# A change to a kernel

A Trainium2 kernel in raw Bass for eight cores. Each change is traced through the code before it is run; then its result is given, and at the end why.

## The inputs

From the reference program:

~~~python
D_MODEL = 2048
BATCH = 4
SEQ = 2048
DEPTH = 1
HEAD_DIM = 128
N_Q_HEADS = 8
N_KV_HEADS = 2
Q_PER_KV = N_Q_HEADS // N_KV_HEADS
ATTN_WIDTH = N_Q_HEADS * HEAD_DIM
KV_WIDTH = N_KV_HEADS * HEAD_DIM
FOURIER_GROUPS = 8
FOURIER_GROUP_DIM = 128
FOURIER_WIDTH = FOURIER_GROUPS * FOURIER_GROUP_DIM
MIX_WIDTH = ATTN_WIDTH + FOURIER_WIDTH
IN_WIDTH = ATTN_WIDTH + 2 * KV_WIDTH + FOURIER_WIDTH
Q_BLOCK = 128
GRID_W = 64
ROPE_THETA = 10000.0
ROPE_PAIRS = HEAD_DIM // 4
D_FF = 5632
CONV_WIDTH = 3
EPS = 1e-6
kernel_name = "hybrid_attn_fourier_convffn_encoder"
def setup_inputs(seed: int = 0) -> dict:
    key = jax.random.key(seed)
    ks = jax.random.split(key, 16)
    f32 = jnp.float32
    def nrm(k, shape, fan_in):
        return jax.random.normal(k, shape, f32) * (fan_in ** -0.5)
    def gain(k, shape):
        return 1.0 + 0.02 * jax.random.normal(k, shape, f32)
    return {
        "x": jax.random.normal(ks[0], (BATCH, SEQ, D_MODEL), f32),
        "norm1_g": gain(ks[1], (DEPTH, D_MODEL)),
        "w_in": nrm(ks[2], (DEPTH, D_MODEL, IN_WIDTH), D_MODEL),
        "q_norm_g": gain(ks[3], (DEPTH, HEAD_DIM)),
        "k_norm_g": gain(ks[4], (DEPTH, HEAD_DIM)),
        "w_fmix": nrm(ks[5], (DEPTH, FOURIER_GROUPS, FOURIER_GROUP_DIM, FOURIER_GROUP_DIM), FOURIER_GROUP_DIM),
        "attn_out_g": gain(ks[6], (DEPTH, ATTN_WIDTH)),
        "fourier_out_g": gain(ks[7], (DEPTH, FOURIER_WIDTH)),
        "w_out": nrm(ks[8], (DEPTH, MIX_WIDTH, D_MODEL), MIX_WIDTH),
        "norm2_g": gain(ks[9], (DEPTH, D_MODEL)),
        "w_up": nrm(ks[10], (DEPTH, D_MODEL, 2 * D_FF), D_MODEL),
        "conv_w": nrm(ks[11], (DEPTH, CONV_WIDTH, 2 * D_FF), CONV_WIDTH),
        "conv_b": 0.01 * jax.random.normal(ks[12], (DEPTH, 2 * D_FF), f32),
        "w_down": nrm(ks[13], (DEPTH, D_FF, D_MODEL), D_FF),
        "final_g": gain(ks[14], (D_MODEL,)),
    }
~~~

## The kernel

This version passes the check below. Parts that the changes do not touch are left out, as marked.

~~~python
import collections
from contextlib import ExitStack
import numpy as np
import ml_dtypes
import concourse.bass as bass
import concourse.mybir as mybir
from concourse.bass_utils import run_bass_kernel_spmd
F32 = mybir.dt.float32
BF16 = mybir.dt.bfloat16
F8 = mybir.dt.float8e4
AF = mybir.ActivationFunctionType
ALU = mybir.AluOpType
AX = mybir.AxisListType
D = 2048
S = 2048
T = 1024
NOWN = T + 2
NF = 257
UT = T + 4
HD = 128
NH = 8
DFF = 5632
NCH = DFF // 128
EPS = 1e-6
BLOCKS = [(0, 4), (4, 8), (12, 8), (20, 8), (28, 8), (36, 8)]
SCALE = 1.0 / float(np.sqrt(HD))
RT_HD = 1.0 / float(np.sqrt(HD))
RT_1024 = 1.0 / float(np.sqrt(1024))
NST = 4
WK_AT = [0, 1, 2, 4, 6, 8, 10, 12, 14, 16]
WV_AT = [0, 2, 4, 8, 12, 16]
POSTS = [("k", t, 0) for t in range(8)] + [("q", t, 0) for t in range(9)]
# ... lines 33 to 35 left out
ROPE_ROWS = [t if kind == "k" else (t if t < 8 else 16) for kind, t, _ in POSTS]
RING = [("post", p) for p in range(4, 17)] + [("f", t) for t in range(8)]
RING += [("post", p) for p in range(17, 34)] + [("fold", i) for i in range(16)]
RING_OF = {what: n for n, what in enumerate(RING)}
TILES_BEFORE = 12
F_EVICTS_BEFORE = 5
def ring_bank(n):
    return 2 + (4 + n) % 5
def tile_value(what):
    return TILES_BEFORE + RING_OF[what] + 1
OTH_AFTER = {("post", 9): (0,), ("post", 10): (1,), ("post", 11): (2,), ("post", 12): (3, 4), ("post", 13): (5,),
             ("post", 14): (6, 7), ("post", 15): (8,), ("post", 16): (9,), ("f", 0): (10,), ("f", 1): (11,),
             ("f", 2): (12, 13), ("f", 3): (14,), ("f", 4): (15,), ("f", 5): (16,)}
TAILS_AFTER = {("post", 4): (0, 1), ("f", 0): (14,), ("f", 1): (15,), ("f", 2): (16,), ("fold", 0): (31, 32),
# ... lines 50 to 52 left out
LAG = 2
NPAIR = 128
Z_UNITS = [(g, a, par) for g in (4, 5, 6, 7, 0, 1, 2, 3) for a in range(2) for par in range(2)]
OT = [4, 5, 6, 0, 1, 2, 3, 7]
NEARLY = 4
FNB = [0, 0, 0, 0, 1, 2, 0, 1]
PVB = [((4, 5, 6)[2 * n % 3], (4, 5, 6)[(2 * n + 1) % 3]) if n < 9 else (4, 5) for n in range(16)]
def _fill_plan():
    units = [("z", u, i) for u in range(32) for i in range(2)]
    second = [("at", tl, i) for tl in range(4) for i in range(2)]
    halo = [[("hs", i) for i in range(4)], [("hp", i) for i in range(8)], [("ht", 0)] + [("hf", j) for j in range(4)],
            [("hss", 0), ("nop", 0), ("nop", 1), ("nop", 2)]]
    for i in range(NEARLY):
        second += [("oe", i, j) for j in range(4)] + halo[i] + [("ot", i, h) for h in range(2)]
    at = {p: [] for p in range(NPAIR + LAG)}
    queue = collections.deque(units)
    later = collections.defaultdict(list)
    sixth = set()
    for p in range(NPAIR + LAG):
        if p == 73:
            queue.extend(second)
        if p >= 75:
            sixth.add(p)
        if queue:
            at[p].append(queue.popleft())
            if p < 2:
                at[p].append(queue.popleft())
        for item in at[p]:
            if item[0] == "oe" and item[2] == 3:
                later[p + 2].append(("root", item[1]))
                later[p + 3].append(("norm", item[1]))
        if p >= LAG and (p - LAG) % 8 == 7 and (p - LAG) // 8 < 15:
            later[p + 2].append(("squares", (p - LAG) // 8))
    assert not queue
    users = []
    user_of = {}
    for p in range(NPAIR + LAG):
        for item in at[p]:
            kind = item[0]
            if kind == "nop":
                continue
            begins = {"z": item[-1] == 0, "at": item[-1] == 0, "ot": item[-1] == 0, "oe": item[-1] % 2 == 0,
                      "hs": item[-1] == 0, "hp": item[-1] == 0, "ht": True, "hf": item[-1] == 0, "hss": True}[kind]
            if begins:
                banks = (6, 7) if p in sixth else (7,)
                users.append((item, banks[len(users) % len(banks)]))
            user_of[item] = len(users) - 1
    return at, later, users, user_of
FILL_AT, LATER_AT, FILL_USERS, FILL_USER = _fill_plan()
LAST_USERS = [("ot", 4), ("late", 0), ("late", 3), ("ot", 5), ("late", 2), ("ot", 6), ("late", 1), ("ot", 7)]
for _w in LAST_USERS:
    FILL_USER[_w] = len(FILL_USERS)
    FILL_USERS.append((_w, (6, 7)[len(FILL_USERS) % 2]))
def _by_act(item):
    return item[0] == "hs" or (item[0] == "z" and Z_UNITS[item[1]][:2] == (4, 0))
FILL_FREED = []
_n_act = _n_dve = 0
for _item, _bank in FILL_USERS:
    if _by_act(_item):
        _n_act += 1
        FILL_FREED.append(("act", _n_act))
    else:
        _n_dve += 1
        FILL_FREED.append(("dve", _n_dve))
def fill_before(user):
    bank = FILL_USERS[user][1]
    for w in range(user - 1, -1, -1):
        if FILL_USERS[w][1] == bank:
            return w
    return None
def fill_freed_dve(what):
    who, value = FILL_FREED[FILL_USER[what]]
    assert who == "dve"
    return value
def head_before(n, u):
    for m in range(n - 1, -1, -1):
        for v in (1, 0):
            if PVB[m][v] == PVB[n][u]:
                return 2 * m + v + 1
    return 0
PW = [(0, 342), (342, 342), (684, 342)]
W0_TILES = [(4, (2,)), (5, (3,)), (6, (2,)), (0, (2, 3)), (1, (0,)), (2, (1,)), (3, (2,)), (7, (4, 5))]
W0_ADDS = {4: (1,), 5: (2,), 6: (3,), 0: (4, 5), 1: (6,), 2: (7,), 3: (8,), 7: (9, 10)}
N_W0 = 10
W_UNITS = [(dc, wi) for cbk, wi in ((1, 0), (1, 1), (1, 2), (2, 0), (3, 0), (2, 1), (3, 1), (2, 2), (3, 2))
           for dc in range(4 * cbk, 4 * cbk + 4)]
W_ADD = {unit: N_W0 + m + 1 for m, unit in enumerate(W_UNITS)}
BACKLOG = [(dc, wi) for wi in range(3) for dc in range(4)]
def _wout_plan():
    sums, squares, parts = [], [], []
    waiting, todo = [], []
    for m, (dc, wi) in enumerate(W_UNITS):
        now = []
        if len(waiting) > (1 if dc > 12 else 0):
            now.append(waiting.pop(0))
            if now[0][0] == 15:
                todo += [(now[0][1], k) for k in range(16)]
        sums.append(now)
        if dc < 12:
            squares.append(([BACKLOG[m]] if m < 12 else []) + [(dc, wi)])
        else:
            squares.append([])
            waiting.append((dc, wi))
        parts.append(todo[:3])
        del todo[:3]
    assert waiting == [(14, 2), (15, 2)] and not todo
    return sums, squares, parts
W_SUMS, W_SQUARES, W_PARTS = _wout_plan()
SQF_ORDER = [u for us in W_SQUARES for u in us]
SQF_AT = {u: i for i, u in enumerate(SQF_ORDER)}
SQF_RING = {}
for _u in SQF_ORDER:
    if _u[0]:
        SQF_RING[_u] = len(SQF_RING)
U2_VALUE = {(0, k): k + 1 for k in range(16)}
U2_VALUE.update({(1, k): 17 + k for k in range(16)})
U2_VALUE["edges"] = 34
U2_VALUE.update({(2, k): 35 + k for k in range(16)})
PRODUCTS = ("m1", "m6", "m7", "m5", "m2", "m3", "m4")
QUADS = ("11", "12", "21", "22")
NPLAIN = 2
TAPS = [QUADS] * NPLAIN + [("22", "11", "12", "21")] * (NCH - NPLAIN)
def product_value(c, name):
    if c < NPLAIN:
        return 4 * c + QUADS.index(name) + 1
    return 4 * NPLAIN + 7 * (c - NPLAIN) + PRODUCTS.index(name) + 1
N_SUMS = {"S2": 4, "S4": 5, "S3": 6}
def nth(c):
    return c - NPLAIN + 1
def tap_value(c, quad):
    return 4 * c + TAPS[c].index(quad) + 1
def conv_value(c, quad):
    return 8 * c + 2 * TAPS[c].index(quad) + 2
def sum_value(c, quad):
    return 3 * (c - NPLAIN) + ("22", "12", "21").index(quad) + 1
N_DOWN = 32 * (len(BLOCKS) - 1)
DOWN_PLACES = (0, 2, 4, 5, 3)
def _down_plan():
    plan = {c: [] for c in range(NCH)}
    n = 0
    for b in range(1, len(BLOCKS)):
        c0, size = BLOCKS[b]
        counts = [4] * size if b < len(BLOCKS) - 1 else [5, 5, 5, 5, 5, 5, 2]
        for i, count in enumerate(counts):
            for place in sorted(DOWN_PLACES[:count]):
                plan[c0 + 1 + i].append((place, n))
                n += 1
    assert n == N_DOWN
    return plan
DOWN_PLAN = _down_plan()
def down_at(c, place):
    return [n for p, n in DOWN_PLAN[c] if p == place]
def down_loads_at(c):
    return [n // 4 + 1 for _, n in DOWN_PLAN[c] if n % 4 == 0 and 2 <= n // 4 + 1 < N_DOWN // 4]
def down_col(load):
    c0, n = BLOCKS[load // 8]
    return c0 * 2048 + (load % 8) * n * 256
def last_col(q):
    return BLOCKS[-1][0] * 2048 + q * BLOCKS[-1][1] * 512
def act_slot(c):
    return c % 16
FIN_W = ((0, 512), (512, 320), (832, 192))
FIN_RING = (6, 7, 0, 1, 2, 3)
Y_AFTER = (2, 2, 3, 3, 3, 3, 2, 0)
def own_map(col0):
    if col0 < 512:
        return [(0, 128, 512 + col0, 1)]
    if col0 == 512:
        return [(0, 1, 0, 1), (1, 127, 511, -1)]
    return [(0, 128, 1024 - col0, -1)]
def z_first(t):
    return (128 * (t - 4), 1) if t >= 4 else (1 + 128 * (3 - t), 2)
class Mark:
    def __init__(self, sem):
        self.sem = sem
        self.n = 0
    def up(self):
        self.n += 1
        return self.n
def build_program():
    nc = bass.Bass("TRN2", target_bir_lowering=False)
    def dram(name, shape, dt=F32, kind="ExternalInput"):
        return nc.dram_tensor(name, list(shape), dt, kind=kind).ap()
    x_d = dram("xT_nat", [128, 16 * NOWN])
    xo_d = dram("xT_own", [128, 16 * NOWN])
    xr_d = dram("xT_oth", [128, 16 * 1024])
    rope_d = dram("rope", [S + 128, 256])
    dft_d = dram("dft", [128, 4 * 4 * NF], BF16)
    rk_d = dram("dftrow", [1, NF], BF16)
    ccs_d = dram("ccs", [128, 256], BF16)
    ident_d = dram("ident", [128, 128], BF16)
    g1_d = dram("g1T", [128, 16])
    hm_d = dram("hmask", [128, 2])
    g2_d = dram("g2T", [128, 16])
    gF_d = dram("gFT", [128, 16])
    ga_d = dram("gaT", [128, 8])
    gf_d = dram("gfT", [128, 8])
    gq_d = dram("gq2", [256])
    gk_d = dram("gk2", [256])
    cw_d = dram("cw", [128, 88 * 3])
    cb_d = dram("cb", [128, 88])
    wf_d = dram("wf", [128, 1024])
    win_d = dram("win", [128, 5 * 8192])
    wout_d = dram("wout", [128, 4 * 8192])
    wup_d = dram("wup", [128, 22 * 8192])
    wdn_d = dram("wdn", [128, 44 * 2048])
    y_d = dram("y", [128, 16 * T], F32, kind="ExternalOutput")
    yT = y_d.rearrange("p (k t) -> p k t", t=T)
    ARENA_BYTES = 212480
    es = ExitStack()
    with es:
        arena = es.enter_context(nc.sbuf_tensor("arena", [128, ARENA_BYTES // 4], F32))
        psum = es.enter_context(nc.psum_tensor("psum", [128, 4096], F32))
        def sem(name):
            return es.enter_context(nc.semaphore(name))
        def at(off, nbytes, dtype=F32, shape=None, **dims):
            ap = arena[:, off // 4:(off + nbytes + 3) // 4]
            if dtype != F32:
                ap = ap.bitcast(dtype)
            return ap.rearrange(shape, **dims) if shape else ap
        def ps(bank, n=512, off=0):
            return psum[:, bank * 512 + off:bank * 512 + off + n]
        def ps_bf(bank):
            return psum[:, bank * 512:(bank + 1) * 512].bitcast(BF16)
        def ps2(bank):
            return psum[:, bank * 512:(bank + 2) * 512]
        R_SLOT, R_F, R_Q, R_MIX, R_A, R_C = 0, 49152, 81920, 114944, 147840, 207744
        slots = [at(R_SLOT + i * 16384, 16384, BF16) for i in range(3)]
        slots_kc = [s_.rearrange("p (k c) -> p k c", c=512) for s_ in slots]
        ident = at(R_C, 256, BF16)
        cw = at(R_C + 256, 1056)
        cb = at(R_C + 1312, 352)
        stat = at(R_C + 1664, 512)
        epsc = at(R_C + 2176, 4)
        junkq = at(R_C + 2184, 1024, F8)
        ones = at(R_C + 3208, 256, BF16)
# ... lines 289 to 315 left out
        CSF = at(R_A, 32 * NF, BF16)
# ... lines 317 to 319 left out
        AB = at(R_A + 16384, 6144, BF16, "p (g a d) -> p g a d", a=3, d=128)
# ... lines 321 to 324 left out
        ZT = at(R_SLOT, 64 * NF, BF16, "p (a g t) -> p a g t", a=2, g=8)
        mixT = at(R_MIX, 32832, BF16, "p (k t) -> p k t", t=1026)
        PT = [at(o + i * 2048, 2048, BF16) for i in range(4)]
# ... lines 328 to 360 left out
        def group(g):
            return psum[:, 1024 * g:1024 * g + 1024].rearrange("p (s c) -> p s c", c=512)[:, :, 0:258]
        def quad_src(c, quad):
            if c < NPLAIN:
                return group(QUADS.index(quad))
            return {"11": group(0), "12": m1s[c % 2], "21": u2s, "22": ws}[quad]
        def quad_dst(quad):
            return (gate if quad[1] == "1" else value)[:, int(quad[0]) - 1].rearrange("p (s c) -> p s c", c=256)
        def quad_channel(c, quad):
            return c if quad[1] == "1" else NCH + c
# ... lines 371 to 376 left out
        def post_src(p):
            kind, t, _ = POSTS[p]
            bank = 2 + p if p < 4 else ring_bank(RING_OF[("post", p)])
            return bank, (128 if t < 8 or kind == "k" else 2), (2 if kind == "k" else 4)
        def post_ss(p):
            return stat[:, (p % 8) * 8:(p % 8) * 8 + 4], stat[:, (p % 8) * 8 + 4:(p % 8) * 8 + 8]
        def post_value(p):
            return 9 + p if p < 4 else tile_value(("post", p))
        def post_col(p):
            kind, t, _ = POSTS[p]
            return t if kind == "q" or t < 8 else 8 + t
        def fold_col(what):
            return f_hi if what else f_lo
# ... lines 390 to 403 left out
        s_s, s_pv, s_z, s_om = (sem(n_) for n_ in ("s_s", "s_pv", "s_z", "s_om"))
        s_w0, s_wu, s_smm, s_m, s_dn = (sem(n_) for n_ in ("s_w0", "s_wu", "s_smm", "s_m", "s_dn"))
        s_fd, s_fs, s_fm = (sem(n_) for n_ in ("s_fd", "s_fs", "s_fm"))
        s_sq, s_r1, s_fev, s_r, s_tail = (sem(n_) for n_ in ("s_sq", "s_r1", "s_fev", "s_r", "s_tail"))
        s_foc, s_abe, s_exp, s_zA = (sem(n_) for n_ in ("s_foc", "s_abe", "s_exp", "s_zA"))
        s_afin, s_eroot, s_fnm, s_hroot = (sem(n_) for n_ in ("s_afin", "s_eroot", "s_fnm", "s_hroot"))
        s_sqf, s_sqb, s_rT, s_m1, s_ct, s_sg = (sem(n_) for n_ in ("s_sqf", "s_sqb", "s_rT", "s_m1", "s_ct", "s_sg"))
# ... lines 411 to 423 left out
        def _(e):
# ... lines 425 to 506 left out
            def oth_sums(k):
                e.wait_ge(s_sq, 16 + k + 1)
                for t in range(8):
                    m = e.matmul(ps(7, 1, 16 + t), xsq[k % 4][:, t * 128:(t + 1) * 128], onec,
                                 start=k == 0 and t == 0, stop=k == 15, skip_group_check=True)
                m.then_inc(s_xst, 1)
# ... lines 513 to 571 left out
            def fill_bank(user):
                w = fill_before(user)
                if w is None:
                    if FILL_USERS[user][1] == 7:
                        e.wait_ge(s_abe, 4)
                    else:
                        e.wait_ge(s_on, 18)
                elif FILL_FREED[w][0] == "act":
                    e.wait_ge(s_zA, FILL_FREED[w][1])
                else:
                    e.wait_ge(s_zD, FILL_FREED[w][1])
            def fold_part(par, a, t, g):
                return fold_col(par)[:, 4 * a + t, g * 128:(g + 1) * 128]
# ... lines 585 to 607 left out
            def turn_part(src, user, i):
                if i == 0:
                    fill_bank(user)
                pb = ps_bf(FILL_USERS[user][1])
                for h in range(4 * i, 4 * i + 4):
                    m = e.transpose(pb[:, h * 128:(h + 1) * 128], src[:, h * 128:(h + 1) * 128], ident)
                if i == 1:
                    m.then_inc(s_z, 1)
            def spectrum(out, t, g):
                i0, st = z_first(t)
                for a in range(2):
                    m = e.matmul(out, ZT[:, a, g, i0:i0 + 128], AB[:, g, a * st, :], start=a == 0, stop=a == 1)
                return m
            def halo_scores(i, b):
                for u in range(8 * i, 8 * i + 8):
                    kv, sc = u // 16, u % 16
                    c = u * 8
                    m = e.matmul(ps(b)[:, c:c + 8].rearrange("p (h t) -> p h t", t=2),
                                 kT[:, kv, sc * 128:(sc + 1) * 128], qT[:, 4 * kv:4 * kv + 4, 1024:1026], start=True,
                                 stop=True)
                return m
            def halo_values(i, b):
                for u in range(4 * i, 4 * i + 4):
                    kv, sc = u // 16, u % 16
                    m = e.matmul(ps(b)[0:8, kv * 129:(kv + 1) * 129], PTh[:, u * 8:u * 8 + 8], Vaug[:, sc, kv, 0:129],
                                 start=sc == 0, stop=sc == 15)
                return m
            def halo_spectrum(j, b):
                pv = ps(b, 16).rearrange("p (h t) -> p h t", t=2)
                tok = j // 2
                i, comps = ((513, (0, 2)), (512, (0, 1)))[tok]
                for g in range(4 * (j % 2), 4 * (j % 2) + 4):
                    for a, cmp_ in enumerate(comps):
                        m = e.matmul(pv[:, g, tok:tok + 1], AB[:, g, cmp_, :], ZT[:, a, g, i:i + 1], start=a == 0,
                                     stop=a == 1)
                return m
# ... lines 644 to 697 left out
            def out_tile(i, bank):
                for g in range(8):
                    m = spectrum(ps(bank + g // 4)[:, (g % 4) * 128:(g % 4 + 1) * 128], OT[i], g)
                m.then_inc(s_om, 1)
# ... lines 702 to 710 left out
            def first_block(t):
                banks = dict(W0_TILES)[t]
                edge = t in (0, 7)
                c0, n = (1 + t * 128 if t else 0), (129 if edge else 128)
                w = slots_kc[2]
                for i in range(4):
                    out = ps(banks[i // 2], n, (i % 2) * 129) if edge else ps(banks[0], n, i * 128)
                    for fc in range(16):
                        m = e.matmul(out, w[:, fc, i * 128:(i + 1) * 128], mixT[:, fc, c0:c0 + n], start=fc == 0,
                                     stop=fc == 15)
                    if i == 3 or (edge and i == 1):
                        m.then_inc(s_w0, 1)
            def last_turn(what, src):
                user = FILL_USER[what]
                turn_part(src, user, 0)
                turn_part(src, user, 1)
# ... lines 727 to 766 left out
            def norm_sum(dc, wi):
                c0, n = PW[wi]
                b = 6 + wi % 2
                q = 4 * wi + dc - 12
                if dc == 12:
                    e.wait_ge(s_accb, wi + 1)
                    e.matmul(ps(b, n), ones, accb[:, c0:c0 + n], start=True, stop=False)
                e.wait_ge(s_sqb, q + 1)
                e.matmul(ps(b, n), ones, sqb3[q % 3][:, 0:n], start=False, stop=dc == 15).then_inc(s_smm, 1)
# ... lines 776 to 791 left out
            def first_quad(quad, half):
# ... lines 793 to 805 left out
                if half == 1:
                    m.then_inc(s_m, 1)
            e.wait_ge(d_up[0], 16)
            e.wait_ge(s_wh, N_W0 + len(W_UNITS))
# ... lines 810 to 817 left out
            first_quad("22", 1)
            for c in range(1, NPLAIN):
                e.wait_ge(d_up[c % 2], 16 * (c // 2 + 1))
                for quad in QUADS:
                    i, j = int(quad[0]) - 1, int(quad[1]) - 1
                    e.wait_ge(s_cv, conv_value(c - 1, quad))
                    for k in range(16):
                        for h in range(2):
                            c0 = 514 * i + 256 * h
                            m = e.matmul(group(QUADS.index(quad))[:, h, :], up_w[c % 2][:, 2 * (k // 8) + j, k % 8, :],
                                         u2T[:, k, c0:c0 + 258], start=k == 0, stop=k == 15, skip_group_check=True)
                    m.then_inc(s_m, 1)
            def product(g, tokens, weights, first, last):
                for k in range(8):
                    for h in range(2):
                        m = e.matmul(group(g)[:, h, :], weights[:, k, :], tokens[:, k, 256 * h:256 * h + 258],
                                     start=first and k == 0, stop=last and k == 7, skip_group_check=True)
                m.then_inc(s_m, 1)
            def down_tile(n):
                load = n // 4
# ... lines 838 to 849 left out
                m.then_inc(s_dn, 1)
            for c in range(NPLAIN, NCH):
                w = up_w[c % 2]
                e.wait_ge(d_up[c % 2], 16 * (c // 2 + 1))
                e.wait_ge(s_cv, conv_value(c - 1, "11"))
                product(0, u_a[0][0], w[:, 0], True, False)
                for n in down_at(c, 0):
                    down_tile(n)
                if c == NPLAIN:
                    e.wait_ge(s_ts, N_SUMS["S2"])
                    e.wait_ge(s_cv, conv_value(c - 1, "12"))
# ... lines 861 to 863 left out
                product(1, S2, T2, True, False)
                if c == NPLAIN:
                    e.wait_ge(s_ts, N_SUMS["S3"])
                    e.wait_ge(s_cv, conv_value(c - 1, "21"))
# ... lines 868 to 879 left out
                for n in down_at(c, 4):
                    down_tile(n)
                if c == NPLAIN:
                    e.wait_ge(s_ts, N_SUMS["S4"])
                e.wait_ge(s_quad, sum_value(c, "22"))
# ... lines 885 to 891 left out
            def last_mms(out, dc, t0, n, j0, j1):
                for j in range(j0, j1):
                    m = e.matmul(out, last_w[dc // 4][:, j, (dc % 4) * 128:(dc % 4 + 1) * 128],
                                 actT[:, act_slot(cbase + j), t0:t0 + n], start=j == 0, stop=j == nch - 1)
                return m
# ... lines 897 to 912 left out
            def last_sum(wv, j):
                if wv == 1:
                    e.wait_ge(s_fb, j + 1)
                    e.matmul(ps(5, 320), ones, sqb[j % 4][:, 0:320], start=j == 0, stop=j == 15).then_inc(s_fm, 1)
                    return
                if j % 2 == 0:
                    e.wait_ge(s_fb, 16 + j // 2 + 1)
                e.matmul(ps(4, 192), ones, sqb[(j // 2) % 4][:, (j % 2) * 192:(j % 2 + 1) * 192], start=j == 0,
                         stop=j == 15).then_inc(s_fm, 1)
# ... lines 922 to 944 left out
        def _(e):
# ... lines 946 to 950 left out
            def square_own(k):
                e.wait_ge(d_stg[k % 4], 16 * (k // 4 + 1))
                if k < 4:
                    e.wait_ge(s_const, 5 + k)
                else:
                    e.wait_ge(s_xst, k - 3)
                e.activation(xsq[k % 4][:, 0:NOWN], stg[k % 4], AF.Square).then_inc(s_sq, 1)
            def square_oth(k):
                e.wait_ge(d_stg[k % 4], 16 * (k // 4 + 5))
                e.wait_ge(s_xst, 16 + k - 3)
                e.activation(xsq[k % 4][:, 0:1024], stg[k % 4][:, 0:1024], AF.Square).then_inc(s_sq, 1)
            def first_norm(c0, c1, i):
                e.wait_ge(s_v1, 2 * i + 1)
                e.activation(r1[:, c0:c1], v1e[:, c0:c1], AF.Ln).then_inc(s_astep, 1)
                e.wait_ge(s_astep, step.up())
                e.activation(r1[:, c0:c1], r1[:, c0:c1], AF.Exp, scale=-0.5).then_inc(s_r1, 1)
# ... lines 967 to 998 left out
            def tail(j):
                kind, t, hb = POSTS[j]
                _, rows, heads = post_src(j)
                dst = kT[:, :, t * 128:(t + 1) * 128] if kind == "k" else \
                    qT[:, 4 * hb:4 * hb + 4, t * 128:t * 128 + rows]
                e.wait_ge(s_trn, j + 1)
                e.activation(dst, ps_bf(j % 2)[:, 0:heads * 128].rearrange("p (h t) -> p h t", t=128)[:, :, 0:rows],
                             AF.Copy).then_inc(s_tail, 1)
# ... lines 1007 to 1034 left out
            def root_of(dst, src, done):
                e.activation(dst, src, AF.Ln, bias=epsc).then_inc(s_astep, 1)
                e.wait_ge(s_astep, step.up())
                e.activation(dst, dst, AF.Exp, scale=-0.5).then_inc(done, 1)
            def attention_root(k):
                e.wait_ge(s_ssum, k + 1)
                root_of(stat[:, 76 + 8 * k:80 + 8 * k], stat[:, 72 + 8 * k:76 + 8 * k], s_afin)
            def out_norm(i):
                pout = ps2(0 if i % 2 == 0 else 4)
                c = 106 + 2 * (i - 4)
                e.wait_ge(s_om, i - 3)
                e.activation(junkq, pout, AF.Square, accum_out=stat[:, c:c + 1], saturate=False,
                             scale=RT_1024).then_inc(s_astep, 1)
                e.wait_ge(s_astep, step.up())
                e.activation(stat[:, c + 1:c + 2], stat[:, c:c + 1], AF.Ln, bias=epsc).then_inc(s_astep, 1)
                e.wait_ge(s_astep, step.up())
                e.activation(stat[:, c + 1:c + 2], stat[:, c + 1:c + 2], AF.Exp, scale=-0.5).then_inc(s_astep, 1)
                e.wait_ge(s_astep, step.up())
                e.activation(f_n[FNB[i]], pout, AF.Identity, scale=stat[:, c + 1:c + 2]).then_inc(s_fnm, 1)
# ... lines 1054 to 1081 left out
            def norm_root(wi):
                c0, n = PW[wi]
                e.wait_ge(s_smm, 4 * wi + 4)
                e.activation(rT[:, c0:c0 + n], ps(6 + wi % 2, n), AF.Ln, bias=epsc, scale=1.0 / D).then_inc(s_astep, 1)
                e.wait_ge(s_astep, step.up())
                e.activation(rT[:, c0:c0 + n], rT[:, c0:c0 + n], AF.Exp, scale=-0.5).then_inc(s_rT, 1)
# ... lines 1088 to 1112 left out
            def tap(c, quad):
                ch = quad_channel(c, quad)
                if c:
                    e.wait_ge(s_act, 2 * (c - 1) + int(quad[0]))
                e.activation(quad_dst(quad), quad_src(c, quad)[:, :, 1:257], AF.Identity, bias=cb[:, ch:ch + 1],
                             scale=cw[:, 3 * ch + 1:3 * ch + 2]).then_inc(s_ct, 1)
            def silu(c, quad):
                e.wait_ge(s_cv, conv_value(c, quad))
                e.activation(quad_dst(quad), quad_dst(quad), AF.Silu).then_inc(s_sg, 1)
            e.wait_ge(d_small, 80)
            for c in range(NPLAIN):
                for i in "12":
                    for quad in (i + "1", i + "2"):
                        e.wait_ge(s_m, product_value(c, quad))
                        tap(c, quad)
                    if (c, i) != (NPLAIN - 1, "2"):
                        silu(c, i + "1")
            for c in range(NPLAIN, NCH):
                if c > NPLAIN:
                    silu(c - 1, "11")
                    e.wait_ge(s_quad, sum_value(c - 1, "21"))
                    tap(c - 1, "21")
                e.wait_ge(s_m, product_value(c, "m1"))
                if c > NPLAIN + 1:
                    e.wait_ge(s_cv, conv_value(c - 2, "12"))
                e.activation(m1s[c % 2], group(0), AF.Copy).then_inc(s_m1, 1)
                silu(c - 1, "21")
                e.wait_ge(s_quad, sum_value(c, "22"))
                tap(c, "22")
                e.wait_ge(s_m, product_value(c, "m2"))
                tap(c, "11")
                e.wait_ge(s_quad, sum_value(c, "12"))
# ... lines 1145 to 1150 left out
            def final_root(wv, bank):
                n = FIN_W[wv][1]
                e.activation(rd[wv][:, 0:n], ps(bank, n), AF.Ln, bias=epsc, scale=1.0 / D).then_inc(s_astep, 1)
                e.wait_ge(s_astep, step.up())
                e.activation(rd[wv][:, 0:n], rd[wv][:, 0:n], AF.Exp, scale=-0.5).then_inc(s_rd, 1)
# ... lines 1156 to 1182 left out
        def _(e):
# ... lines 1184 to 1190 left out
            def gain(own, k):
                e.wait_ge(d_stg[k % 4], 16 * (k // 4 + (1 if own else 5)))
                if own:
                    e.tensor_scalar(uO[:, k, :], stg[k % 4], g1T[:, k:k + 1], None, ALU.mult).then_inc(s_xcv, 1)
                else:
                    e.tensor_scalar(uR[:, k, :], stg[k % 4][:, 0:1024], g1T[:, k:k + 1], None,
                                    ALU.mult).then_inc(s_xcv, 1)
            def first_norm(c0, c1, i):
                e.wait_ge(s_xst, 16 * (i + 1))
                e.tensor_scalar(v1e[:, c0:c1], ps(7, c1 - c0, c0), 1.0 / D, EPS, ALU.mult, ALU.add).then_inc(s_v1, 1)
                e.wait_ge(s_r1, i + 1)
                e.tensor_scalar(v1e[:, c0:c1], v1e[:, c0:c1], EPS, None, ALU.mult).then_inc(s_v1, 1)
# ... lines 1203 to 1270 left out
            def turned_heads(pv, col0):
                for p0, n, m0, st in own_map(col0):
                    md = mixT[:, 0:8, m0 + 1:m0 + 1 + n] if st > 0 else mixT[:, 0:8, m0 + 1:m0 + 1 - n:-1]
                    m = e.tensor_tensor(md, pv[:, :, p0:p0 + n], gaT.unsqueeze(2).to_broadcast([128, 8, n]), ALU.mult)
                m.then_inc(s_zD, 1)
            def turned_spectrum(pv, t):
                c0 = 1 + t * 128
                md = mixT[:, 8:16, c0:c0 + 128] if t >= 4 else mixT[:, 8:16, c0 + 127:c0 - 1:-1]
                e.tensor_tensor(md, pv, gfT.unsqueeze(2).to_broadcast([128, 8, 128]), ALU.mult).then_inc(s_zD, 1)
# ... lines 1280 to 1330 left out
            def head_done(n):
                h = n % 8
                for u in range(2):
                    pv = ps(PVB[n][u], 258).rearrange("p (t c) -> p t c", c=129)
                    c = 64 + (n % 2) * 4 + 2 * u
                    e.wait_ge(s_pv, 2 * n + u + 1)
                    e.reciprocal(stat[:, c:c + 2].unsqueeze(2), pv[:, :, 128:129]).then_inc(s_vstep, 1)
                    e.wait_ge(s_vstep, step.up())
                    e.tensor_tensor(O_sb[:, 2 * u:2 * u + 2, h, :], pv[:, :, 0:128],
                                    stat[:, c:c + 2].unsqueeze(2).to_broadcast([128, 2, 128]), ALU.mult).then_inc(s_on, 1)
            def head_squares(n):
                h = n % 8
                e.wait_ge(s_on, 2 * n + 2)
                e.scalar_tensor_tensor(sqa.rearrange("p (t c) -> p t c", t=4), O_sb[:, :, h, :], 1.0 / 1024.0,
                                       O_sb[:, :, h, :], ALU.mult, ALU.mult).then_inc(s_vstep, 1)
                e.wait_ge(s_vstep, step.up())
                e.tensor_reduce(ssh[:, :, h], sqa.rearrange("p (t c) -> p t c", t=4), AX.X, ALU.add).then_inc(s_sqr, 1)
            def attention_norm(k):
                e.wait_ge(s_sqr, 8 * k + 8)
                e.tensor_reduce(stat[:, 72 + 8 * k:76 + 8 * k], ssh, AX.X, ALU.add).then_inc(s_ssum, 1)
                e.wait_ge(s_afin, k + 1)
                for tl in range(4):
                    e.tensor_scalar(a_tm[tl], O_sb[:, tl, :, :].rearrange("p h c -> p (h c)"),
                                    stat[:, 76 + 8 * k + tl:77 + 8 * k + tl], None, ALU.mult).then_inc(s_atm, 1)
# ... lines 1355 to 1369 left out
            def first_add(t):
                banks = dict(W0_TILES)[t]
                edge = t in (0, 7)
                c0, n = (1 + t * 128 if t else 0), (129 if edge else 128)
                for i, value in enumerate(W0_ADDS[t]):
                    a, b = (2 * i, 2 * i + 2) if edge else (0, 4)
                    hv = hT[:, a:b, c0:c0 + n]
                    e.wait_ge(s_w0, value)
                    e.tensor_tensor(hv, ps(banks[i], (b - a) * n).rearrange("p (d t) -> p d t", t=n), hv,
                                    ALU.add).then_inc(s_wh, 1)
            def last_heads(tl):
                user = FILL_USER[("late", tl)]
                e.wait_ge(s_z, user + 1)
                turned_heads(ps_bf(FILL_USERS[user][1]).rearrange("p (h t) -> p h t", t=128), 512 + tl * 128)
            def last_spectrum(i):
                user = FILL_USER[("ot", i)]
                e.wait_ge(s_z, user + 1)
                turned_spectrum(ps_bf(FILL_USERS[user][1]).rearrange("p (h t) -> p h t", t=128), OT[i])
# ... lines 1388 to 1396 left out
                    m = e.scalar_tensor_tensor(mixT[:, 8 * k:8 * k + 8, 1025 * tok], ohT[:, k, :, tok],
                                               stat[:, 102 + 2 * k + tok:103 + 2 * k + tok], gfT if k else gaT, ALU.mult,
                                               ALU.mult)
            m.then_inc(s_hf, 1)
            first_add(6)
            last_heads(0)
            last_heads(3)
            last_spectrum(5)
            first_add(0)
            last_heads(2)
            last_spectrum(6)
            first_add(1)
            last_heads(1)
            last_spectrum(7)
            first_add(2)
            first_add(3)
            first_add(7)
            def norm_part(wi, k):
                c0, n = PW[wi]
                dst, src, r_ = u2T[:, k, c0:c0 + n], hT[:, k, c0:c0 + n], rT[:, c0:c0 + n]
                if wi == 1:
                    dst = u2T[:, k, c0:c0 + 346].rearrange("p (s c) -> p s c", c=173)[:, :, 0:171]
                    src, r_ = src.rearrange("p (s c) -> p s c", c=171), r_.rearrange("p (s c) -> p s c", c=171)
                elif wi == 2:
                    dst = u2T[:, k, c0 + 2:c0 + 2 + n]
                if k == 0:
                    e.wait_ge(s_rT, wi + 1)
                elif k == 15:
                    e.wait_ge(s_wh, W_ADD[(15, wi)])
                e.scalar_tensor_tensor(dst, src, g2T[:, k:k + 1], r_, ALU.mult, ALU.mult).then_inc(s_u2, 1)
                if (wi, k) == (1, 15):
                    e.wait_ge(s_u2, U2_VALUE[(1, 15)])
                    for to, at_ in ((513, 515), (514, 512)):
                        e.tensor_scalar(u2T[:, :, to:to + 1], u2T[:, :, at_:at_ + 1], hm[:, 1:2], None,
                                        ALU.mult).then_inc(s_u2, 1)
            e.wait_ge(d_small, 80)
            for m_, (dc, wi) in enumerate(W_UNITS):
                c0, n = PW[wi]
                hv = hT[:, dc, c0:c0 + n]
                if dc == 12:
                    e.wait_ge(s_acc, SQF_RING[(11, wi)] + 1)
                    e.tensor_copy(accb[:, c0:c0 + n], acc[:, c0:c0 + n]).then_inc(s_accb, 1)
                e.wait_ge(s_wu, m_ + 1)
                if wi == 0:
                    e.wait_ge(d_hx[dc], 16)
                e.tensor_tensor(hv, ps(m_ % 4, n), hv, ALU.add).then_inc(s_wh, 1)
                for d_, w_ in W_SQUARES[m_]:
                    if d_ == 0:
                        continue
                    s0, n_ = PW[w_]
                    i = SQF_RING[(d_, w_)]
                    if i:
                        e.wait_ge(s_acc, i)
                    e.wait_ge(s_sqf, i + 1)
                    e.tensor_tensor(acc[:, s0:s0 + n_], acc[:, s0:s0 + n_], sqf[i % 2][:, 0:n_],
                                    ALU.add).then_inc(s_acc, 1)
                for part in W_PARTS[m_]:
                    norm_part(*part)
            def weight_sums(c):
                w = up_w[c % 2]
                e.wait_ge(d_up[c % 2], 16 * (c // 2 + 1))
                if c > NPLAIN:
                    e.wait_ge(s_m, product_value(c - 1, "m5"))
                e.tensor_tensor(T1, w[:, 1], w[:, 0], ALU.subtract).then_inc(s_tv, 1)
                e.wait_ge(s_tv, 2 * nth(c) - 1)
                e.tensor_tensor(T2, w[:, 3], T1, ALU.subtract).then_inc(s_tv, 1)
                e.tensor_tensor(w[:, 1], w[:, 3], w[:, 1], ALU.subtract).then_inc(s_tp, 1)
            def fourth_sum(c):
                if c > NPLAIN:
                    e.wait_ge(s_m, product_value(c - 1, "m4"))
                e.wait_ge(s_tv, 2 * nth(c))
                e.tensor_tensor(T4, up_w[c % 2][:, 2], T2, ALU.subtract).then_inc(s_tp, 1)
            def token_sum(name, c0, c1):
                a11, a12, a21, a22 = (u_a[i][j][:, :, c0:c1] for i in range(2) for j in range(2))
                s1, s2, s4 = (t_[:, :, c0:c1] for t_ in (S1, S2, S4))
                out, a, b, op = {"S1": (s1, a21, a22, ALU.add), "S2": (s2, s1, a11, ALU.subtract),
                                 "S4": (s4, a12, s2, ALU.subtract), "S3": (a21, a11, a21, ALU.subtract)}[name]
                e.tensor_tensor(out, a, b, op).then_inc(s_ts, 1)
            e.wait_ge(s_u2, U2_VALUE["edges"])
            token_sum("S1", 0, 172)
            e.wait_ge(s_ts, 1)
            token_sum("S2", 0, 172)
            for k in range(16):
                norm_part(2, k)
            def conv(c, quad):
                ch = quad_channel(c, quad)
                src, dst = quad_src(c, quad), quad_dst(quad)
                e.wait_ge(s_ct, tap_value(c, quad))
                e.scalar_tensor_tensor(dst, src[:, :, 0:256], cw[:, 3 * ch:3 * ch + 1], dst, ALU.mult,
                                       ALU.add).then_inc(s_cv, 1)
                e.wait_ge(s_cv, conv_value(c, quad) - 1)
                e.scalar_tensor_tensor(dst, src[:, :, 2:258], cw[:, 3 * ch + 2:3 * ch + 3], dst, ALU.mult,
                                       ALU.add).then_inc(s_cv, 1)
            def gated(c, i):
                e.wait_ge(s_cv, conv_value(c, f"{i + 1}2"))
                e.wait_ge(s_sg, 2 * c + i + 1)
                e.tensor_tensor(actT[:, act_slot(c), 512 * i:512 * i + 512], value[:, i], gate[:, i],
                                ALU.mult).then_inc(s_act, 1)
            def down_adds(c, place):
                for n in down_at(c, place):
                    hv = hT[:, (n // 2) % 16, 1 + 512 * (n % 2):513 + 512 * (n % 2)]
                    e.wait_ge(s_dn, n + 1)
                    e.tensor_tensor(hv, ps(6 + n % 2), hv, ALU.add).then_inc(s_dh, 1)
            conv(0, "11")
            conv(0, "12")
            e.wait_ge(s_u2, U2_VALUE[(2, 15)])
            token_sum("S1", 172, 514)
            e.wait_ge(s_ts, 3)
            token_sum("S2", 172, 514)
            gated(0, 0)
            conv(0, "21")
            conv(0, "22")
            e.wait_ge(s_ts, N_SUMS["S2"])
            token_sum("S4", 0, 514)
            gated(0, 1)
            conv(1, "11")
            conv(1, "12")
            weight_sums(NPLAIN)
            gated(1, 0)
            e.wait_ge(s_m, product_value(1, "22"))
            token_sum("S3", 0, 514)
            conv(1, "21")
            conv(1, "22")
            for c in range(NPLAIN, NCH):
                if c > NPLAIN:
                    e.wait_ge(s_m, product_value(c - 1, "m4"))
                    e.tensor_tensor(u2s, group(2), u2s, ALU.add).then_inc(s_quad, 1)
                    conv(c - 1, "12")
                    gated(c - 1, 0)
                    down_adds(c - 1, 5)
                    conv(c - 1, "21")
                down_adds(c, 0)
                e.wait_ge(s_m, product_value(c, "m6"))
                e.wait_ge(s_m1, nth(c))
                if c > NPLAIN:
                    e.wait_ge(s_cv, conv_value(c - 1, "21"))
                e.tensor_tensor(u2s, group(1), m1s[c % 2], ALU.add).then_inc(s_u2s, 1)
                gated(c - 1, 1)
                e.wait_ge(s_m, product_value(c, "m7"))
                e.tensor_tensor(ws, group(2), m1s[c % 2], ALU.add).then_inc(s_ws, 1)
                fourth_sum(c)
                down_adds(c, 2)
                e.wait_ge(s_m, product_value(c, "m5"))
                e.wait_ge(s_ws, nth(c))
                e.tensor_tensor(ws, group(1), ws, ALU.add).then_inc(s_quad, 1)
                down_adds(c, 3)
                conv(c, "22")
                conv(c, "11")
                down_adds(c, 4)
                e.wait_ge(s_m, product_value(c, "m3"))
                e.tensor_tensor(m1s[c % 2], group(1), m1s[c % 2], ALU.add).then_inc(s_quad, 1)
                if c + 1 < NCH:
                    weight_sums(c + 1)
            c = NCH - 1
            e.wait_ge(s_m, product_value(c, "m4"))
            e.tensor_tensor(u2s, group(2), u2s, ALU.add).then_inc(s_quad, 1)
            conv(c, "12")
            gated(c, 0)
            conv(c, "21")
            gated(c, 1)
            def last_add(m_, dc0, dc1, t0, n):
                hv = hT[:, dc0:dc1, 1 + t0:1 + t0 + n]
                e.wait_ge(s_fd, m_ + 1)
                e.tensor_tensor(hv, ps(FIN_RING[m_ % 6], (dc1 - dc0) * n).rearrange("p (d t) -> p d t", t=n), hv,
                                ALU.add).then_inc(s_fh, 1)
            def square_sum(j):
                if j >= 2:
                    e.wait_ge(s_fa, j - 1)
                e.wait_ge(s_fq, j + 1)
                e.tensor_tensor(accd if j < 15 else accdb, accd, sqd[j % 3], ALU.add).then_inc(s_fa, 1)
            def scale_out(dc, wv):
                t0, n = FIN_W[wv]
                hv = hT[:, dc, 1 + t0:1 + t0 + n]
                if dc == 0:
                    e.wait_ge(s_rd, wv + 1)
                if wv == 1:
                    e.wait_ge(s_fh, 16 + dc + 1)
                e.scalar_tensor_tensor(hv, hv, gFT[:, dc:dc + 1], rd[wv][:, 0:n], ALU.mult, ALU.mult).then_inc(s_y, 1)
            for dc in range(16):
                last_add(dc, dc, dc + 1, 0, 512)
                if dc >= 2:
                    square_sum(dc - 1)
            square_sum(15)
            for dc in range(16):
                last_add(16 + dc, dc, dc + 1, 512, 320)
                if dc >= 2:
                    scale_out(dc - 2, 0)
            out = 14
            for gi in range(8):
                last_add(32 + gi, 2 * gi, 2 * gi + 2, 832, 192)
                for _ in range(Y_AFTER[gi]):
                    scale_out(out % 16, out // 16)
                    out += 1
            for a in range(0, 16, 4):
                if a == 0:
                    e.wait_ge(s_rd, 3)
                e.wait_ge(s_fh, 32 + a // 2 + 2)
                e.tensor_tensor(hT[:, a:a + 4, 833:1025], hg[:, a:a + 4, :],
                                rd[2][:, 0:192].unsqueeze(1).to_broadcast([128, 4, 192]), ALU.mult).then_inc(s_y, 1)
        @block.gpsimd
        def _(e):
            def weights(dst, src, done):
                e.dma_start(out=dst, in_=src, max_dma_last_dim=8192).then_inc(done, 16)
            def piece(blk, slot, a, b, done):
                weights(slots[slot][:, a * 512:b * 512], win_d[:, blk * 8192 + a * 512:blk * 8192 + b * 512], done)
            for i in range(9):
                if i >= 4:
                    e.wait_ge(s_xcv, WK_AT[i] - 4)
                piece(3, 0, WK_AT[i], WK_AT[i + 1], d_wk[i])
            e.wait_ge(s_xcv, 15)
            for i in range(5):
                piece(2, 1, WV_AT[i], WV_AT[i + 1], d_wv[i])
            def table(r):
                if r == 0:
                    e.wait_ge(d_gk, 16)
                elif r == 8:
                    e.wait_ge(d_gq, 16)
                e.wait_ge(d_rope[r % 4], 16 * (r // 4 + 1))
                e.tensor_tensor(ropet[r % 4], ropet[r % 4], gq_bc if POSTS[r][0] == "q" else gk_bc,
                                ALU.mult).then_inc(s_rpm, 1)
            for r in range(4):
                table(r)
            weights(slots[2], win_d[:, 0:8192], d_win0)
            e.wait_ge(s_tile, 8)
            weights(slots[0], win_d[:, 4 * 8192:5 * 8192], d_win4)
            for r in range(4, 20):
                table(r)
            e.wait_ge(s_tile, tile_value(("post", 16)))
            weights(slots[2], win_d[:, 8192:2 * 8192], d_win1)
            for r in range(20, 34):
                table(r)
            e.wait_ge(s_tile, tile_value(("post", 33)))
            weights(slots[2], win_d[:, 3 * 8192:4 * 8192], d_win3)
            e.dma_start(out=wfb, in_=wf_d).then_inc(d_wf, 16)
            e.wait_ge(s_tile, tile_value(("fold", 15)))
            weights(slots[2], wout_d[:, 0:8192], d_wo0)
            e.wait_ge(s_z, 32)
            weights(wx, wout_d[:, 8192:2 * 8192], d_wx)
# ... lines 1635 to 1637 left out
            def up_load(c):
                weights(up_w[c % 2].rearrange("p q k c -> p (q k c)"), wup_d[:, c * 4096:(c + 1) * 4096], d_up[c % 2])
            def down_load(load):
                n = BLOCKS[load // 8][1] * 256
                weights(down_w[load % 2].rearrange("p j c -> p (j c)")[:, 0:n],
                        wdn_d[:, down_col(load):down_col(load) + n], d_dn[load % 2])
            def last_load(q):
                weights(last_w[q].rearrange("p j c -> p (j c)"), wdn_d[:, last_col(q):last_col(q) + 4096], d_last[q])
# ... lines 1646 to 1650 left out
            down_load(1)
            for c in range(NPLAIN):
                e.wait_ge(s_m, product_value(c, "22"))
                up_load(c + 2)
            for c in range(NPLAIN, NCH):
                for load in down_loads_at(c):
                    e.wait_ge(s_dn, 4 * (load - 1))
                    down_load(load)
                if c + 1 == NCH:
                    e.wait_ge(s_dn, N_DOWN)
                    last_load(1)
                e.wait_ge(s_m, product_value(c, "m3"))
                e.wait_ge(s_tp, 2 * nth(c))
                if c + 2 < NCH:
                    up_load(c + 2)
                else:
                    last_load(0 if c + 2 == NCH else 2)
            e.wait_ge(s_m, product_value(NCH - 1, "m4"))
            last_load(3)
        @block.sync
# ... lines 1671 to 1679 left out
            def rope(r):
                if r >= 4:
                    e.wait_ge(s_rot, r - 3)
                row = ROPE_ROWS[r] * 128
                e.dma_start(out=ropet[r % 4], in_=rope_d[row:row + 128, :]).then_inc(d_rope[r % 4], 16)
            def other(k):
                e.wait_ge(s_sq, 13 + k)
                e.wait_ge(s_xcv, 13 + k)
                e.dma_start(out=stg[k % 4][:, 0:1024], in_=xr_d[:, k * 1024:(k + 1) * 1024]).then_inc(d_stg[k % 4], 16)
# ... lines 1689 to 1712 left out
            def residual(dc):
                e.dma_start(out=hT[:, dc, :], in_=x_d[:, dc * NOWN:(dc + 1) * NOWN]).then_inc(d_hx[dc], 16)
# ... lines 1715 to 1721 left out
            def result(dc0, dc1, wv):
                t0, n = FIN_W[wv]
                e.dma_start(out=yT[:, dc0:dc1, t0:t0 + n],
                            in_=hT[:, dc0:dc1, 1 + t0:1 + t0 + n]).then_inc(d_y[(dc0 // 2) % 4], 16)
# ... lines 1726 to 1735 left out
def _token_order(half):
    base = half * T
    j = np.arange(512)
    own = np.arange(-512, 512)
    mir = np.concatenate([j, np.where(j == 0, -512, -j)])
    oth = np.concatenate([1024 + j, np.where(j == 0, 512, 1024 - j)])
    halo = np.array([-513, 512])
    tok = lambda i: (i + base) % S
    return tok(own), tok(mir), tok(oth), tok(halo)
# ... lines 1745 to 1772 left out
def _channel_dft():
    c = np.arange(128)
    ang = 2.0 * np.pi * ((c[:, None] * c[None, :]) % 128) / 128.0
    cc = np.cos(ang) / np.sqrt(128.0)
    ns = -np.sin(ang) / np.sqrt(128.0)
    return np.concatenate([cc, ns], axis=1).astype(ml_dtypes.bfloat16)
def _with_swap(g):
    g = np.asarray(g, np.float32)[0]
    return np.concatenate([g, g.reshape(2, 2, 32)[:, ::-1, :].reshape(128)])
def _tile_rows(w, ncols_blk):
    K, N = w.shape
    nk = K // 128
    nb = N // ncols_blk
    a = w.reshape(nk, 128, nb, ncols_blk).transpose(1, 2, 0, 3)
    return np.ascontiguousarray(a).reshape(128, nb * nk * ncols_blk)
def prep_inputs(x, norm1_g, w_in, q_norm_g, k_norm_g, w_fmix, attn_out_g, fourier_out_g, w_out, norm2_g,
# ... lines 1789 to 1824 left out
    for c in range(8):
# ... lines 1826 to 1834 left out
        m["hmask"] = np.tile(np.array([[1 - half, half]], f32), (128, 1))
# ... lines 1836 to 1841 left out
_NC_CACHE = {}
def kernel(**inputs):
    in_maps = prep_inputs(**inputs)
    if "nc" not in _NC_CACHE:
        _NC_CACHE["nc"] = build_program()
    nc = _NC_CACHE["nc"]
    res = run_bass_kernel_spmd(nc, in_maps, core_ids=list(range(8)))
    out = np.empty((4, S, D), dtype=np.float32)
    for c in range(8):
        b, half = c // 2, c % 2
        y = np.asarray(res.results[c]["y"], dtype=np.float32)
        out[b, _token_order(half)[0]] = y.reshape(128, 16, T).transpose(2, 1, 0).reshape(T, D)
    return out
~~~

## The check

Each version is built for the chip and then run in the instruction-level simulator with its race detector on. The run must end, and the outputs must be finite and agree with the reference within bounds. A version can fail by a data race, a semaphore race, a deadlock, NaN or inf, wrong values, a read of memory that it has not written, or a refusal by the build. The simulator fills memory that was never written with NaN and refuses most reads of bytes that still belong to an earlier tile.

## Change 1, to the kernel above

~~~diff
--- before.py
+++ after.py
@@ -170,7 +170,7 @@
 U2_VALUE.update({(2, k): 35 + k for k in range(16)})
 PRODUCTS = ("m1", "m6", "m7", "m5", "m2", "m3", "m4")
 QUADS = ("11", "12", "21", "22")
-NPLAIN = 2
+NPLAIN = 4
 TAPS = [QUADS] * NPLAIN + [("22", "11", "12", "21")] * (NCH - NPLAIN)
 def product_value(c, name):
     if c < NPLAIN:
@@ -1509,14 +1509,22 @@
             e.wait_ge(s_ts, N_SUMS["S2"])
             token_sum("S4", 0, 514)
             gated(0, 1)
-            conv(1, "11")
-            conv(1, "12")
+            for c in range(1, NPLAIN - 1):
+                conv(c, "11")
+                conv(c, "12")
+                gated(c, 0)
+                conv(c, "21")
+                conv(c, "22")
+                gated(c, 1)
+            c = NPLAIN - 1
+            conv(c, "11")
+            conv(c, "12")
             weight_sums(NPLAIN)
-            gated(1, 0)
-            e.wait_ge(s_m, product_value(1, "22"))
+            gated(c, 0)
+            e.wait_ge(s_m, product_value(c, "22"))
             token_sum("S3", 0, 514)
-            conv(1, "21")
-            conv(1, "22")
+            conv(c, "21")
+            conv(c, "22")
             for c in range(NPLAIN, NCH):
                 if c > NPLAIN:
                     e.wait_ge(s_m, product_value(c - 1, "m4"))
~~~

### Trace

1. The diff by hunk.
 - `NPLAIN = 4`: alters `TAPS`, `product_value`, `nth`, `sum_value`, `quad_src`, and every loop over `range(NPLAIN)` or `range(NPLAIN, NCH)` on PE, ACT, DVE and GpSimd. It touches `s_m`, `s_ct`, `s_cv`, `s_tv`, `s_tp`, `s_quad`, `s_m1`, `d_up`, `up_w` and PSUM groups 0 to 3.
 - The vector hunk: adds a loop over chunks 1 and 2 (`conv` and `gated`), and turns the constant chunk 1 into `c = NPLAIN - 1` = 3 for the convs, `gated(c, 0)` and the wait before `token_sum("S3", ...)`.

2. Constants. `product_value(c, "22")` is 4, 8, 12, 16 for chunks 0 to 3. `product_value(4, "m1")` is 16+0+1 = 17, and "m4" of chunk 4 is 23. On PE, chunk 0 goes through `first_quad`, whose body is partly left out. The loop `for c in range(1, NPLAIN)` increments `s_m` once per quad for chunks 1, 2, 3: 12 increments, so 16 in all provided chunk 0 gives 4, as its `half == 1` increments and the value table have it. Each `product` adds one; seven per later chunk fits the table.

3. Up weights. Does each chunk meet its own load? GpSimd runs `for c in range(NPLAIN)` with `e.wait_ge(s_m, product_value(c, "22"))`, then `up_load(c + 2)`: loads 2, 3, 4, 5 at `s_m` 4, 8, 12, 16. The main loop then starts at c = 4 with `up_load(6)`, so no load is skipped or doubled. PE waits `16 * (c // 2 + 1)`: chunk 2 waits `d_up[0]` >= 32, chunk 3 waits `d_up[1]` >= 32, chunk 4 waits `d_up[0]` >= 48. Load 4 overwrites `up_w[0]` only after all four quads of chunk 2, the last plain reader. Load 6 waits for m3 of chunk 4 and `s_tp` >= `2 * nth(4)` = 2, so both `weight_sums(4)` and `fourth_sum(4)` have finished with the slot. Two loads on one `d_up` semaphore cannot overlap: load 4 follows chunk 2's products, which waited for load 2 in full. The last trip, c = 43, takes `last_load(2)`, as before.

4. Plain chunks on DVE. What is the order? It runs chunk 0; then chunk 1 (11, 12, gated 0, 21, 22, gated 1); chunk 2 likewise; then conv(3, "11"), conv(3, "12"), `weight_sums(4)`, `gated(3, 0)`, S3, conv(3, "21"), conv(3, "22"). `conv_value(c, quad)` is `8 * c + 2 * index + 2`, and `TAPS[1..3]` is now `QUADS`, so chunk 1 gives 10, 12, 14, 16, chunk 2 gives 18 to 24, chunk 3 gives 26 to 32. The execution order agrees. Each conv's second instruction waits for the first through `conv_value - 1`, which covers the read-after-write on `dst` that the Trainium skill says the DRAIN does not make safe.

5. ACT against that order. For each plain chunk it issues tap 11, tap 12, silu 11, tap 21, tap 22, silu 21, with only silu 21 of chunk 3 put off by `(c, i) != (NPLAIN - 1, "2")`. `tap_value(3, "11")` is 13 and matches. Can `gate` be overwritten early? Tap(2, "11") waits `s_act` >= 2*1+1 = 3, which is `gated(1, 0)`; tap(2, "21") waits for 4, `gated(1, 1)`. Both are in the new loop. Removing chunk 1's old tail is safe because `gated(1, 1)` is now at the end of its trip, not in the Strassen loop.

6. Does anything there wait in a ring? `gated(1, 1)` needs `s_sg` >= 2+1+1 = 4: silu(0) two, silu(1, "11"), silu(1, "21"). The last waits for conv(1, "21") = 14, which DVE issues before that gated. ACT's tap(1, "21") waits for `s_act` >= 2, `gated(0, 1)`, issued before. PE's chunk 2 quads wait for chunk 1's convs, and DVE waits for PE only through taps of the chunk it is on. No ring appears.

7. `weight_sums(4)` sits before conv(3, "21"). It waits `d_up[0]` >= 48, hence load 4, hence `s_m` >= 12, which is chunk 2 finished. Chunk 2's PE quads need conv of chunk 1, already done. It does not wait for PE's chunk 3, and GpSimd reaches load 4 before load 5. That closes. The `c > NPLAIN` guard skips the m5 wait at c = 4, where no earlier product has read `T1` or `T2`.

8. PSUM. Chunk c's quad q writes `group(QUADS.index(q))`, banks 2q and 2q+1, after `s_cv` reaches `conv_value(c - 1, quad)`, both convs. Those convs follow the ACT tap through `s_ct`, and the tap follows `s_m`. So PE write, ACT read, DVE read, next PE write is a chain in every bank for chunks 1 to 3. Chunk 4's m1 writes group 0 after `conv_value(3, "11")` = 26; groups 1 and 2 wait for "12" and "21" of chunk 3, by `c == NPLAIN`. Group 3 (banks 6, 7) is next used by the down tiles. The first is at c = 5, place 0 (block 1 has c0 = 4, plan key 4+1+0 = 5), after PE waited `conv_value(4, "11")`. `TAPS[4]` starts with "22", "11", so that is 32+2+2 = 36, above chunk 3's last value of 32. Closed.

9. S3 in place. `token_sum("S3")` rewrites `u_a[1][0]`, which plain quads "21" and "22" of chunk 3 read. A wait still naming chunk 1 would let it clobber them; the hunk has `product_value(c, "22")` with c = 3, value 16, and PE issues "22" last. The Trainium skill's TensorE page says matmuls complete in program order, so that covers "21" too. S1 and S2 have read the old values: `S4` waited for `s_ts` >= 4. The first product with S3 waits `N_SUMS["S3"]` when c == NPLAIN.

10. Entering the Strassen loop, c = 4. `down_adds(4, 0)` is empty. DVE waits m6 and `s_m1` >= `nth(4)` = 1, writes `u2s`, then `gated(3, 1)` needs `s_sg` >= 8. ACT copies m1 to `m1s[0]`, then does the deferred silu(3, "21"), after `conv_value(3, "21")` = 30, already counted. ACT's tap(4, "22") then waits `s_act` >= 8. `sum_value(4, "22")` is 1, 12 is 2, 21 is 3, in the order in which `s_quad` is raised. At c = 5, `conv_value(4, "21")` and the `c > NPLAIN` lines act on chunk 4, the first Strassen chunk. `c > NPLAIN + 1` first protects `m1s[0]` at c = 6, its second use.

11. Down plan. It is keyed from c = 5 to 43, independent of `NPLAIN`; both PE and GpSimd loops start at 4, so no key is lost. Load 2 comes at n = 4, c = 6. `act_slot` holds chunks 0 to 3 in slots 0 to 3, unread until c = 5. The act wait in `down_tile` is left out; `gated(3, 1)` is in trip 4, where it stood before, with the same `s_act` numbering.

12. Values and space. Plain and Strassen chunks read one weight layout: index `2 * (k // 8) + j`. Chunks 2 and 3 are computed directly, with fewer bf16 sums. No buffer is added, and no new operand kind appears. Addresses of `T1`, `S1`, `m1s` are left out, but each is now first used later, after the same predecessors.

13. Weighing. No fault was met. The riskiest access is S3's in-place write under chunk 3's matmuls, closed by `e.wait_ge(s_m, product_value(c, "22"))` with c = 3. The remaining doubt is a count fixed to chunk 2 in an unseen line. The forecast is a pass.

Verdict before the run: it passes the check (chance of passing: 92 in 100).

### Result

The version passed the check. It also gave the right result on a Trainium2 chip.

## Why change 1 passed

A near version failed with a data race:

~~~text
PsumBankConflict: PSUM bank conflict (core 0): Activation READ(psum) and the earlier PE WRITE(psum) both use PSUM bank 6, partitions 0-31, and nothing orders them: the earlier instruction is PE instruction #4982 and engine Activation is only synchronized with PE instructions through #4962.
Prior Instruction I-5583 :  PE Matmult out=[dt.float32@psum_set+3072:[[4096, 128], [1, 512]]] in=[dt.bfloat16@arena_set+60544:[[106240, 128], [1, 512]], dt.bfloat16@arena_set+4864:[[106240, 128], [1, 128]]] start_tensor_calc=False stop_tensor_calc=True tile_size=(128, 128) tile_position=(0, 0)  update:S[s_dn]++1
[cut]
~~~

From that version to this one:

~~~diff
--- before.py
+++ after.py
@@ -171,5 +171,5 @@
 PRODUCTS = ("m1", "m6", "m7", "m5", "m2", "m3", "m4")
 QUADS = ("11", "12", "21", "22")
-NPLAIN = 5
+NPLAIN = 4
 TAPS = [QUADS] * NPLAIN + [("22", "11", "12", "21")] * (NCH - NPLAIN)
 def product_value(c, name):
~~~

The change could most easily have broken in banks 6 and 7, shared by plain quad "22" (`group(3)`) and the down tiles (`ps(6 + n % 2)`). The first down tile comes at c = 5, place 0, and the last printed `s_cv` wait before it is `e.wait_ge(s_cv, conv_value(c - 1, "11"))`.

With `NPLAIN = 4`, chunk 4 is not plain. `TAPS[4]` begins "22", "11", so that wait is for 32 + 2 + 2 = 36, above chunk 3's last value, 32. ACT's last read of `group(3)`, `tap(3, "22")`, precedes those convs. Chunk 4's "22" is read from `ws`, not `group(3)`.

With `NPLAIN = 5`, chunk 4 is plain and "11" comes first. The wait is for 34, while "22" finishes at 40, and the place-0 down tile comes before the "12" and "21" waits. So PE writes bank 6 (offset 3072 = 6 × 512) while `tap(4, "22")` may still read it. The message gives a PE write updating `s_dn` and an Activation read of bank 6; in ACT's printed chunk loops only the tap of a plain "22" reads `group(3)`, and those of chunks 0 to 3 are ordered before chunk 4's "22" by PE's `s_cv` waits, so the read is this tap. The gap from #4962 to #4982 is 20, matching 16 m1 matmuls plus likely 4 in the tile.

The rule is in the message and the PSUM skill page: two engines may not use one bank and quadrant unordered. The chip run also gave the right result.

The trace in hindsight. The forecast was right. Step 8 decided it, with 36 against 32, the point where the near version fails.

Step 6 is false: "DVE waits for PE only through taps of the chunk it is on". Before S3, DVE waits directly with `e.wait_ge(s_m, product_value(c, "22"))`.

Step 9 is false: "S1 and S2 have read the old values". S2 reads `s1` and `a11`, not `a21`.

Step 12 is false: "each is now first used later". `token_sum("S1", 0, 172)` did not move.

None of these alters the outcome. Steps 2, 11 and 12 lean on left-out lines (`first_quad`, `down_tile`, the buffer addresses). The pass settles, for this version, the doubt about a count fixed to chunk 2 in an unseen line.

To carry over. When a constant moves the boundary between two kinds of loop trip, recompute the waits that take their values from a per-trip order table, and check that the first later writer of each shared PSUM bank waits past the last reader of the old kind.
